# A change to a kernel

A Trainium2 kernel in raw Bass. Each change is traced through the code before it is run; then its result is given, and at the end why.

## The inputs

From the reference program:

~~~python
D_MODEL = 1024
BATCH = 1
SEQ = 256
DEPTH = 2
N_A_LAYERS = DEPTH // 2
N_B_LAYERS = DEPTH - N_A_LAYERS
CONV_WIDTH = 3
FFN_HIDDEN = -(-8 * D_MODEL // (3 * 256)) * 256
N_HEADS = 16
N_KV_GROUPS = 4
HEADS_PER_GROUP = N_HEADS // N_KV_GROUPS
HEAD_DIM = 64
L_CMP = 32
D_CMP = 16
L_SLC = 64
N_SEL = 16
WINDOW = 512
CMP_HIDDEN = 256
Q_BLOCK = 64
N_KV_SETS = 6
RMS_EPS = 1e-5
NEG_INF = -1e30
FORCE_BONUS = 1e4
DEPTH_2 = 1
ATTN_WIDTH = D_MODEL // 2
ATTN_HEAD_DIM = 64
N_ATTN_HEADS = ATTN_WIDTH // ATTN_HEAD_DIM
MLSTM_WIDTH = D_MODEL - ATTN_WIDTH
N_MLSTM_HEADS = 4
MLSTM_HEAD_DIM = MLSTM_WIDTH // N_MLSTM_HEADS
MLSTM_CHUNK = 64
CONV_WIDTH_2 = 4
DILATED_PATTERNS = ((128, 1), (512, 4), (2048, 16))
ATTN_BLOCK = 128
ATTN_SCALE = ATTN_HEAD_DIM ** -0.5
D_FF = ((8 * D_MODEL // 3 + 255) // 256) * 256
N_MOD = 6
RMS_EPS_2 = 1e-6
IN_COLS = sum(IN_SPLITS)
_drawn_inputs = setup_inputs
def setup_inputs(seed=0):
    out = dict(first_inputs(seed))
    for name, value in second_inputs(seed + 1).items():
        if name != "x":
            out[name + "_2"] = value
    return out
def setup_inputs(seed=0):
    import zlib
    import numpy as np
    out = dict(_drawn_inputs(seed))
    spreads = {}
    factors = {'kv_norm': 7.14,
     'cmp_pe_k': 8.0,
     'cmp_pe_v': 8.0,
     'b_norm': 8.0,
     'f_norm': 2.959,
     'g_mix_2': 4.337,
     'b_conv_2': 64.0,
     'b_igate_2': 200.0,
     'q_norm_g_2': 8.0,
     'k_norm_g_2': 8.0,
     'mlstm_norm_g_2': 19.65,
     'g_ffn_2': 4.078}
    for name, (base, spread) in spreads.items():
        noise = np.random.default_rng([zlib.crc32(name.encode()), seed]).standard_normal(out[name].shape)
        drawn = base * np.exp(spread * noise) if base else spread * noise
        out[name] = __import__('jax').numpy.asarray(drawn.astype(out[name].dtype))
    for name, factor in factors.items():
        out[name] = (out[name] * factor).astype(out[name].dtype)
    return out
~~~

## The kernel

This version passes the check below. Parts that the changes do not touch are left out, as marked.

~~~python
from contextlib import ExitStack
import concourse.bass as bass
from concourse import mybir
F32 = mybir.dt.float32
F32R = mybir.dt.float32r
ALU = mybir.AluOpType
ACT = mybir.ActivationFunctionType
AX_X = mybir.AxisListType.X
P = 128
T = 256
TT = T // P
D = 1024
KT = D // P
FFN = 2816
FT = FFN // P
NH, NG = 16, 4
HD = 64
NH2 = 8
# ... lines 19 to 32 left out
KV = F0 + FT
QG = KV + 6
WO = QG + 4
# ... lines 36 to 66 left out
def layer_kernel(nc, t, out, last_stage=7):
    ctx = ExitStack()
    def sb(name, shape, dt=F32, on=ctx):
        return on.enter_context(nc.sbuf_tensor(name, shape, dt))
# ... lines 71 to 76 left out
    opa_hi = sb("opa_hi", [P, KT, T], F32R)
    opa_lo = sb("opa_lo", [P, KT, T], F32R)
# ... lines 79 to 82 left out
    rstd = sb("rstd", [P, T])
    ident = sb("ident", [P, P])
    ones = sb("ones", [P, P])
# ... lines 86 to 89 left out
    mod = sb("mod", [P, 48])
# ... lines 91 to 105 left out
    gates = sb("gates", [P, TT, 48])
# ... lines 107 to 111 left out
    cmp_bias = sb("cmp_bias", [P, TT, NH, 16], on=over_c)
    over_c.close()
    comb = sb("comb", [16, 2, T])
    any_vis = sb("any_vis", [P, TT])
# ... lines 116 to 118 left out
    sel4 = sb("sel4", [NM, NM, P])
    small = sb("small", [P, 64])
    cfac = sb("cfac", [P, TT, NH])
    over = ExitStack()
    ada_acc = sb("ada_acc", [P, 6 * D], on=over)
    ada_raw = sb("ada_raw", [P, 2, 2, 512], on=over)
    over.close()
    over = ExitStack()
    qk_a = sb("qk_a", [P, KT, T], on=over)
    v_a = sb("v_a", [P, TT, 512], on=over)
    qk_m = sb("qk_m", [P, KT, T], on=over)
    v_m = sb("v_m", [P, TT, 512], on=over)
    og_s = sb("og_s", [P, NM, T], on=over)
    a_col = sb("a_col", [P, TT, NM], on=over)
    sb("pad_a", [P, 8192 - 7168 - 8], on=over)
    ctx.push(over)
    over_b = ExitStack()
    opb_hi = sb("opb_hi", [P, KT, T], F32R, on=over_b)
    opb_lo = sb("opb_lo", [P, KT, T], F32R, on=over_b)
    d_raw = sb("d_raw", [P, 2, 2, D], on=over_b)
    d_hi = sb("d_hi", [P, 2, D], F32R, on=over_b)
    d_lo = sb("d_lo", [P, 2, D], F32R, on=over_b)
    over_b.close()
    over_b = ExitStack()
    e_even = sb("e_even", [P, 2, 768], on=over_b)
    pt_buf = sb("pt_buf", [P, 1536], on=over_b)
    sb("pad_b", [P, 4096 - 3072], on=over_b)
    k_dup = sb("k_dup", [P, 2, NG, T], on=over_b)
    v_tok = sb("v_tok", [P, 2, TT, T], on=over_b)
    over_x = ExitStack()
    x_cmp = sb("x_cmp", [P, 2, NG, 288], on=over_x)
    over_x.close()
    e_odd = sb("e_odd", [P, 2, 768], on=over_b)
    c_tmp = sb("c_tmp", [P, 2 * T], on=over_b)
    sb("pad_x", [P, 2 * NG * 288 - 2 * 768 - 2 * T], on=over_b)
    over_x = ExitStack()
    b_cmp = sb("b_cmp", [P, 16, NG, 16], on=over_x)
    over_x.close()
    bias_h = sb("bias_h", [P, 2, 384], on=over_b)
# ... lines 158 to 161 left out
    w2_k = sb("w2_k", [P, 2, 2, HD], on=over_b)
    w2_v = sb("w2_v", [P, 2, HD], on=over_b)
    over_b.close()
    over_b = ExitStack()
# ... lines 166 to 180 left out
    ps = ctx.enter_context(nc.psum_tensor("ps", [P, 8, 512], F32))
# ... lines 182 to 192 left out
    g_done, g_evac = sem("g_done"), sem("g_evac")
    d_done, tail_done = sem("d_done"), sem("tail_done")
    opa_hi_made, opa_made = sem("opa_hi_made"), sem("opa_made")
    opb_hi_made, opb_made = sem("opb_hi_made"), sem("opb_made")
    csil_made = sem("csil_made")
    ada_added, ada_summed, mod_made = sem("ada_added"), sem("ada_summed"), sem("mod_made")
# ... lines 199 to 203 left out
    gu_made, gate_scaled, k_copied, r_turned = sem("gu_made"), sem("gate_scaled"), sem("k_copied"), sem("r_turned")
# ... lines 205 to 208 left out
    kc_done, kc_made = sem("kc_done"), sem("kc_made")
    gate_done, gate_exp, gate_turned, gates_made = (sem("gate_done"), sem("gate_exp"), sem("gate_turned"),
                                                    sem("gates_made"))
    cs_done, cs_shift, cs_exp, cs_made = sem("cs_done"), sem("cs_shift"), sem("cs_exp"), sem("cs_made")
    pct_done, pct_made = sem("pct_done"), sem("pct_made")
    bias_made = sem("bias_made")
    scored, shifted, exp_made, scaled = sem("scored"), sem("shifted"), sem("exp_made"), sem("scaled")
    pt_done, pt_copied, pv_done = sem("pt_done"), sem("pt_copied"), sem("pv_done")
# ... lines 217 to 231 left out
    def halves(ap):
        return ap.rearrange("p k (two n) -> p k two n", two=2)
    def pair(bank, n=T):
        return ps[:, bank, 0:2 * n].rearrange("p (a n) -> p a n", a=2)
# ... lines 236 to 242 stand in the diff
        return g_raw[:, slot, :, :].rearrange("p k n -> p (k n)").rearrange("p (l n) -> p l n", l=16)
    def par_col(name, i=0, n=1):
        return par[:, ROWS[name] + i:ROWS[name] + i + n]
    def raw_step(g):
        c = CHUNK_OF[g]
        return raw_cols(c % 2, g % 2, CHUNKS[c][0] == "pair")
    def raw_cols(slot, half, paired):
        if paired:
            return halves(g_raw[:, slot, :, :])[:, :, :, half * P:(half + 1) * P]
        return g_raw[:, slot, :, half * 256:(half + 1) * 256]
    def part_view(parts, g, paired):
        return halves(parts[:, g % 2, :, :]) if paired else parts[:, g % 2, :, :]
    def mod_col(i):
        return mod[:, i:i + 1]
    q_t = ybuf
    r_next = gu[:, 0, 0, :]
    r_sq = gu[:, 0, 1, :]
    pct = gu[:, 0, :, :]
# ... lines 261 to 269 stand in the diff
    def norm_index(n):
        return n if n < 5 else n - 1
    def e_of(h):
        return (e_even if h // 2 % 2 else e_odd)[:, h % 2, :]
    SOFTMAX = ((1, 0, 0, 256), (1, 1, 256, 256), (0, 0, 512, 128), (0, 1, 640, 128))
    PT_NSA = 3 * NH // 2
    def c4(ap):
        return ap.rearrange("p (x n) -> p x n", n=16)
    A_FILL = {"n0": 0, "n1": 1, "n2": 2, "attn": 3, "n5": 4, "mix": 5, "n6": 6}
    B_FILL = {"b": 4, "n3": 12}
    def piece_ready(eng, n, j):
        if n == 0:
            eng.wait_ge(x_loaded[j // 2], 16)
        elif n in (1, 3, 6):
            eng.wait_ge(g_evac, evacs({1: AO, 3: WO, 6: MO}[n] + j))
# ... lines 285 to 302 left out
        for first, n, w in ((BG, 4, t["a_w_in"][0]), (AO, 4, t["a_w_out"][0]), (KV, 6, t["w_kv"]),
                            (QG, 4, t["b_w_qg"][0]), (WO, 4, t["b_w_o"][0]),
                            (MX, 14, t["w_in_2"][0]), (MO, 4, t["w_out_2"][0])):
# ... lines 306 to 426 left out
        for a, lo, w in ((1, 0, 256), (0, 256, 128)):
# ... lines 428 to 450 left out
        for lo, w in ((0, 256), (256, 128)):
# ... lines 452 to 493 left out
    def _(act):
        def split_g(g):
            if g >= glimit:
                return
            c = CHUNK_OF[g]
            act.wait_ge(g_loaded[c % 2], 32 * (c // 2 + 1))
            if g >= 2:
                act.wait_ge(g_done, g - 1)
            paired = CHUNKS[c][0] == "pair"
            act.activation(part_view(g_hi, g, paired), raw_step(g), ACT.Copy).then_inc(g_hi_made, 1)
        def gained_hi(n, j, buf, signal, gain, first=0):
# ... lines 505 to 590 left out
        for h, made in ((0, first_hi), (1, g_hi_made)):
            ks = slice(4 * h, 4 * h + 4)
# ... lines 593 to 601 left out
        for i in range(8):
            act.wait_ge(g_done, CV + i + 1)
            if i >= 2:
                act.wait_ge(g_evac, i - 1)
            act.activation(gu[:, i % 2, 0, :], ps[:, gbank(CV + i), 0:T], ACT.Copy).then_inc(c_copied, 1)
            if i >= 1:
                split_g(CV + i + 2)
        act.activation(csil[:, :], par_col("c_2", 0, 8), ACT.Silu).then_inc(csil_made, 1)
        act.wait_ge(side_loaded, 64)
        act.activation(qg_hi[:, :, :], qg_raw[:, :, :], ACT.Copy).then_inc(side_hi, 1)
        act.activation(if_hi[:, :, 0:NM], if_raw[:, :, 0:NM], ACT.Copy)
        act.activation(if_hi[:, :, 32:36], if_raw[:, :, NM:2 * NM], ACT.Copy).then_inc(side_hi, 1)
        for s in range(4):
            split_g(BG + s + 2)
            act.wait_ge(g_evac, BG + s + 1)
            act.activation(opb_hi[:, 2 * s:2 * s + 2, :], ybuf[:, 2 * s:2 * s + 2, :], ACT.Copy).then_inc(opb_hi_made, 1)
# ... lines 618 to 620 left out
        if last_stage >= 3:
# ... lines 622 to 630 left out
            def pad_copies(s):
                act.wait_ge(g_evac, evacs(KV + s))
                act.wait_ge(pad_made, 2)
                tiles = kv_tiles(s)
                x = x_cmp[:, s, :, :].rearrange("p (t two) n -> p t two n", two=2)
                act.activation(x[0:HD, :, 0, 0:T], tiles[0:HD], ACT.Copy)
                act.activation(x[HD:P, :, 0, 0:T - 1], tiles[0:HD, :, 1:T], ACT.Copy).then_inc(kv_copied, 1)
            def key_copies(s):
                act.wait_ge(g_evac, evacs(KV + s))
                tiles = kv_tiles(s)
                k = k_dup[:, (s - 2) // 2, :, :].rearrange("p (t two) n -> p t two n", two=2)
                act.activation(k[0:HD, :, 0, :], tiles[0:HD], ACT.Copy)
                act.activation(k[HD:P, :, 0, :], tiles[0:HD], ACT.Copy).then_inc(kv_copied, 1)
# ... lines 644 to 652 left out
            split_g(QG)
            split_g(QG + 1)
            act.wait_ge(cmp_hid_done, 2)
            for a in range(2):
                src = ps[:, 1, a * 64:(a + 1) * 64].rearrange("p (g n) -> p g n", g=NG)
                act.activation(vrep[:, a, :].rearrange("p (g h n) -> p g h n", g=NG, h=4),
                               src.unsqueeze(2).to_broadcast([P, NG, 4, 16]), ACT.Silu).then_inc(cmp_hid_silu, 1)
            act.wait_ge(gate_scaled, 1)
# ... lines 661 to 667 stand in the diff
                for a, b, lo, w in SOFTMAX:
                    x = e_of(h)[:, lo:lo + w]
                    i = 4 * e + 2 * a + b
                    last = act.activation(x, x, ACT.Exp, bias=nmax[:, j % 2, i:i + 1], scale=-1.0,
                                          accum_out=zsum[:, j % 2, i:i + 1])
# ... lines 673 to 683 stand in the diff
                if 1 <= j < NH // 2 + 1:
                    for q in range(3):
# ... lines 686 to 698 stand in the diff
        if last_stage >= 5:
            for j in range(4):
                squares(4, j)
            act.wait_ge(ms_made, 1)
            act.activation(r_next, r_next, ACT.Sqrt, scale=1.0 / D).then_inc(rms_made, 1)
            act.activation(rstd[:, :], rstd[:, :], ACT.Sqrt).then_inc(rms_made, 1)
            hi_of_y([(opa_hi, opa_hi_made, Y_BASE[5], 0)])
            def evac_values(s):
# ... lines 707 to 709 left out
                act.activation(v[:, :, n * T:(n + 1) * T], pair(gbank(MX + s)), ACT.Copy).then_inc(act_evac, 1)
            def evac_conv(s):
# ... lines 712 to 715 left out
                act.activation(zpad[:, :, 4:T + 4], pair(gbank(MX + s)), ACT.Copy).then_inc(act_evac, 1)
            def tap_conv(s):
                act.wait_ge(act_evac, s - 3)
                for a in range(2):
                    i = 2 * ((s - 5) // 2) + a
                    act.activation(qk_m[:, i, :], zpad[:, a, 1:T + 1], ACT.Identity, scale=par_col("w_conv_2", i),
                                   bias=par_col("b_conv_2", i)).then_inc(conv_tapped, 1)
# ... lines 723 to 726 left out
            def head_squares(s):
                b = MX_COLS[s]
                act.wait_ge(g_evac, evacs(MX + s))
# ... lines 730 to 735 left out
            def head_root(s):
# ... lines 737 to 739 left out
                act.activation(y, y, ACT.Exp, scale=-0.5).then_inc(qk_root, 1)
            def dil_exps(p):
                for e in range(2):
                    act.wait_ge(shifted, NH + 2 * p + e + 1)
# ... lines 744 to 747 left out
            def dil_copies(p):
                act.wait_ge(pt_done, PT_NSA + 2 * p + 1)
                if p >= 1:
                    act.wait_ge(pv_done, NH + 2 * p)
                act.activation(pt_dil[:, 0:512], ps[:, 2, :], ACT.Copy).then_inc(pt_copied, 1)
                act.wait_ge(pt_done, PT_NSA + 2 * p + 2)
                act.activation(pt_dil[:, 512:768], ps[:, 3, 0:T], ACT.Copy).then_inc(pt_copied, 1)
            def dil_out(p):
                act.wait_ge(pv_done, NH + 2 * p + 2)
                act.activation(dil_hi[:, p, :], ps[:, 3, T:2 * T], ACT.Copy).then_inc(opa_hi_made, 1)
# ... lines 758 to 861 left out
    def _(dve):
        links = [0]
        def own(ins):
            links[0] += 1
            ins.then_inc(dve_own, 1)
            dve.wait_ge(dve_own, links[0])
        def split_g(g):
            if g >= glimit:
                return
            paired = CHUNKS[CHUNK_OF[g]][0] == "pair"
            dve.wait_ge(g_hi_made, g + 1)
            dve.tensor_tensor(part_view(g_lo, g, paired), raw_step(g), part_view(g_hi, g, paired).bitcast(F32),
                              ALU.subtract).then_inc(g_lo_made, 1)
        def add_squares(n, pieces=(1, 2, 3)):
            for j in pieces:
                dve.wait_ge(sq_made, 4 * norm_index(n) + j + 1)
                ins = dve.tensor_tensor(ybuf[:, 0:2, :], ybuf[:, 0:2, :], ybuf[:, 2 * j:2 * j + 2, :], ALU.add)
# ... lines 879 to 882 left out
        def norm_parts(scale, fills):
            for hi, lo, hi_signal, hi0, lo_signal, gain, bias in fills:
# ... lines 885 to 889 left out
                for k in range(KT):
# ... lines 891 to 894 left out
                    if bias is None:
                        ins = dve.tensor_tensor(lo[:, k, :], ybuf[:, k, :], h, ALU.subtract)
                    else:
                        ins = dve.scalar_tensor_tensor(out=lo[:, k, :], in0=ybuf[:, k, :], scalar=mod_col(bias + k),
                                                       in1=h, op0=ALU.add, op1=ALU.subtract)
                    ins.then_inc(lo_signal, 1)
        def gained_lo(j, hi, lo, hi_signal, hi0, lo_signal, gain, first=0):
            for k in (2 * j, 2 * j + 1):
                dve.wait_ge(hi_signal, hi0 + k + 1)
                dve.scalar_tensor_tensor(out=lo[:, k, :], in0=xres[:, k, :], scalar=par_col(gain, first + k),
                                         in1=hi[:, k, :].bitcast(F32), op0=ALU.mult,
                                         op1=ALU.subtract).then_inc(lo_signal, 1)
# ... lines 907 to 911 left out
        def split_d(dslot, slot, n, j):
            dve.wait_ge(d_hi_made, n)
            dve.tensor_tensor(d_lo[:, dslot, :], d_raw[:, slot, j, :], d_hi[:, dslot, :].bitcast(F32),
                              ALU.subtract).then_inc(d_lo_made, 1)
        def ada_pair(f, i, q):
            m0 = 24 * f + q
            dve.wait_ge(ada_loaded[q % 2], i * 32 + 16 * (m0 // 2 + 1))
            acc = ada_acc[:, bass.ds(i * 512 + 3072 * f, 512)]
            for half in range(2):
                k, raw = 2 * q + half, ada_raw[:, q % 2, half, :]
                if k == 0:
                    ins = dve.tensor_scalar(acc, raw, csil[:, 0:1], None, ALU.mult)
                else:
                    dve.wait_ge(ada_added, i * 8 + 48 * f + k)
                    ins = dve.scalar_tensor_tensor(out=acc, in0=raw, scalar=csil[:, k:k + 1], in1=acc,
# ... lines 927 to 935 stand in the diff
        def ffn(f, norm, fill=None, gain=None, bias=None, follow=None):
            g0, d0, c0, dc0 = FFNS[f], FT * f, CHUNK_OF[FFNS[f]], FT // 2 * f
            def step(i, r, tail=False, ahead=False, first=False):
                s4 = i * 4
                g, u = gu[:, r % 2, 0, :], gu[:, r % 2, 1, :]
                if f < 2:
                    dve.wait_ge(g_done, s4 + (g0 + r + 1))
                    dve.tensor_tensor(gu[:, r % 2, :, :], pair(gbank(g0 + r)),
                                      rstd[:, :].unsqueeze(1).to_broadcast([P, 2, T]), ALU.mult).then_inc(gu_made, 1)
# ... lines 945 to 950 left out
                if not tail and not ahead:
                    c = c0 + (r + 2) // 2
                    dve.wait_ge(g_hi_made, s4 + (g0 + r + 3))
                    dve.tensor_tensor(part_view(g_lo, g0 + r, True), raw_cols(c % 2, r % 2, True),
                                      part_view(g_hi, g0 + r, True).bitcast(F32), ALU.subtract).then_inc(g_lo_made, 1)
                dve.wait_ge(hid_hi_made, s4 + (d0 + r + 1))
                dve.tensor_tensor(hid_lo[:, r % 2, :], u, hid_hi[:, r % 2, :].bitcast(F32),
                                  ALU.subtract).then_inc(hid_lo_made, 1)
# ... lines 959 to 979 left out
            if f == 1:
                dve.wait_ge(mod_made, 1)
# ... lines 982 to 990 left out
            for j in range(4):
# ... lines 992 to 1001 left out
                for k in (2 * j, 2 * j + 1):
                    ins = dve.scalar_tensor_tensor(out=xres[:, k, :], in0=pair(j)[:, k % 2, :], scalar=mod_col(40 + k),
# ... lines 1004 to 1011 left out
        for h, hi, lo in ((0, first_hi, first_lo), (1, g_hi_made, g_lo_made)):
            ks = slice(4 * h, 4 * h + 4)
# ... lines 1014 to 1039 left out
        for i in range(2):
            c = slice(32 * i, 32 * i + NM)
            ins = dve.tensor_tensor(if_lo[:, :, c], if_raw[:, :, NM * i:NM * i + NM], if_hi[:, :, c].bitcast(F32),
# ... lines 1043 to 1073 left out
        if last_stage >= 3:
# ... lines 1075 to 1078 left out
            dve.memset(x_cmp[HD:P, :, :, 255:256], 0.0).then_inc(pad_made, 1)
# ... lines 1080 to 1083 left out
            def cmp_blocks(w):
                pe = par_col("cmp_pe_v" if w else "cmp_pe_k", 0, 16)
                for q in range(2):
                    x = x_cmp[:, w, :, 16 * q:16 * q + 256].rearrange("p g (n l two) -> p l g n two", l=8, two=2)
                    e = pe[:, 8 * q:8 * q + 8].unsqueeze(2).unsqueeze(3).to_broadcast([P, 8, NG, 16])
                    dve.tensor_tensor(b_cmp[:, 8 * q:8 * q + 8, :, :], x[:, :, :, :, 0], e, ALU.add).then_inc(b_cmp_made, 1)
            for s in range(6):
                g = KV + s
                dve.wait_ge(g_done, g + 1)
                tiles = pair(gbank(g))
# ... lines 1094 to 1100 left out
                else:
# ... lines 1102 to 1109 left out
                    else:
                        k = k_dup[:, (s - 2) // 2, :, :].rearrange("p (t two) n -> p t two n", two=2)
                        dve.tensor_copy(k[0:HD, :, 1, :], kv[HD:P])
                        dve.tensor_copy(k[HD:P, :, 1, :], kv[HD:P]).then_inc(k_copied, 1)
# ... lines 1114 to 1124 left out
                if s >= 4:
                    split_g(QG + s - 4)
                    ada_pair(0, 5, s - 2)
            def evac_q(s):
                g = QG + s
                dve.wait_ge(g_done, g + 1)
                evac(dve.scalar_tensor_tensor(out=q_t[:, 2 * s:2 * s + 2, :], in0=pair(gbank(g)), scalar=HD ** -0.5,
                                              in1=r_both, op0=ALU.mult, op1=ALU.mult), g)
# ... lines 1133 to 1143 stand in the diff
            dve.wait_ge(consts, c_block1)
# ... lines 1145 to 1159 stand in the diff
                f = fac[:, s, i0:i0 + 4]
                own(dve.reciprocal(f, zsum[:, s, i0:i0 + 4]))
                f4 = f.rearrange("p (a b) -> p a b", a=TT)
                own(dve.tensor_tensor(f4, f4, gates[:, :, 3 * h + 1:3 * h + 3], ALU.mult))
                for a, b, lo, w in SOFTMAX:
                    x = e_of(h)[:, lo:lo + w]
                    i = i0 + 2 * a + b
                    last = dve.tensor_scalar(x, x, fac[:, s, i:i + 1], None, ALU.mult)
                last.then_inc(scaled, 1)
            def shift(h):
                dve.wait_ge(scored, h + 1)
                dve.wait_ge(bias_made, h + 1)
                for a, b, lo, w in SOFTMAX:
                    i = 4 * (h % 2) + 2 * a + b
                    src = ps[:, 2 * (h % 2) + (1 - a), b * w:(b + 1) * w]
                    bias = bias_h[:, h % 2, 0:256] if a else bias_h[:, h % 2, 256:384]
# ... lines 1176 to 1214 stand in the diff
        if last_stage >= 5:
            total = gu[:, 1, :, :]
            for j in range(1, 4):
                dve.wait_ge(sq_made, 4 * 4 + j + 1)
                ins = dve.tensor_tensor(total, ybuf[:, 0:2, :] if j == 1 else total, ybuf[:, 2 * j:2 * j + 2, :], ALU.add)
                if j < 3:
                    own(ins)
# ... lines 1222 to 1226 left out
            dve.scalar_tensor_tensor(out=r_next, in0=rstd[:, :], scalar=1e-6 * D, in1=ps[:, 0, T:2 * T],
                                     op0=ALU.mult, op1=ALU.add).then_inc(ms_made, 1)
# ... lines 1229 to 1235 left out
            def scale_residual(s):
                for k in (2 * s, 2 * s + 1):
                    ins = dve.scalar_tensor_tensor(out=xres[:, k, :], in0=xres[:, k, :],
# ... lines 1239 to 1241 left out
            def scale_heads(s):
                dve.wait_ge(qk_root, s + (3 if s < 2 else 5))
                for k in (2 * MX_COLS[s], 2 * MX_COLS[s] + 1):
                    ins = dve.scalar_tensor_tensor(out=qk_a[:, k, :], in0=qk_a[:, k, :],
# ... lines 1246 to 1248 left out
            def gate_rows():
# ... lines 1250 to 1257 left out
                dve.tensor_tensor(rows[:, 6, :], rows[:, 2, :], rows[:, 4, :], ALU.add).then_inc(rows_made, 1)
            def dil_shift(p):
                dve.wait_ge(consts, c_dil)
                for e in range(2):
                    dve.wait_ge(scored, NH + 2 * p + e + 1)
# ... lines 1263 to 1267 left out
            def dil_normalize(p):
                for e in range(2):
                    dve.wait_ge(exp_made, NH + 2 * p + e + 1)
# ... lines 1271 to 1285 left out
            def conv(n):
                for w in (1, 2, 3):
                    for a in range(2):
# ... lines 1289 to 1293 left out
                        ins = dve.scalar_tensor_tensor(out=qk_m[:, i, :], in0=zpad[:, a, 1 + w:T + 1 + w],
# ... lines 1295 to 1365 left out
        if last_stage >= 6:
# ... lines 1367 to 1392 left out
            for m in range(NM):
# ... lines 1394 to 1396 left out
                dve.tensor_tensor(opa_lo[:, 4 + m, :], mix[:, m, :], opa_hi[:, 4 + m, :].bitcast(F32),
                                  ALU.subtract).then_inc(opa_made, 1)
            for s in range(4):
                dve.wait_ge(g_done, MO + s + 1)
                for a in range(2):
                    k = 2 * s + a
                    ins = dve.scalar_tensor_tensor(out=xres[:, k, :], in0=pair(gbank(MO + s))[:, a, :],
# ... lines 1404 to 1413 left out
    def _(pe):
        def g_step(g, hi, lo, ready, tokens_out=False, waited=False, ks=range(KT), first_half=None):
            slot = g % 2
            b = gbank(g)
            if not waited and ks[0] == 0:
                pe.wait_ge(g_hi_made, g + 1)
                pe.wait_ge(g_lo_made, g + 1)
                if g >= 4:
                    g_free(g - 4)
            for k in ks:
                ready(k)
                if first_half is not None:
                    hi, lo = first_half if k < 4 else (opa_hi, opa_lo)
                for a in range(2):
                    for n, (w, x) in enumerate(((g_hi, hi), (g_hi, lo), (g_lo, hi))):
                        wt, xt = w[:, slot, k, :], x[:, k, :]
                        st = dict(start=(k == 0 and a == 0 and n == 0), stop=(k == KT - 1 and n == 2),
                                  skip_group_check=True)
                        if tokens_out:
                            mm = pe.matmul(pair(b)[:, a, :], xt[:, a * P:(a + 1) * P], wt, **st)
                        else:
                            mm = pe.matmul(pair(b)[:, a, :], wt[:, a * P:(a + 1) * P], xt, **st)
            if ks[-1] == KT - 1:
                mm.then_inc(g_done, 1)
        def g_free(g):
            for f, first in enumerate(FFNS):
                if first <= g < first + FT:
                    pe.wait_ge(hid_made, FT * f + g - first + 1)
# ... lines 1442 to 1445 left out
            pe.wait_ge(g_evac, evacs(g))
        def no_wait(k):
            pass
        def filled(signal, before, per=1):
            return lambda k: pe.wait_ge(signal, before + k // per + 1)
        def a_filled(fill):
            return filled(opa_made, 8 * A_FILL[fill])
        def sum_squares(n):
            pe.wait_ge(sq_added, norm_index(n) + 1)
            for k in (0, 1, 6, 7) if n == 6 else (0, 1):
                if k == 6:
                    pe.wait_ge(sq_made, 4 * norm_index(n) + 4)
                mm = pe.matmul(ps[:, 0, 0:T], ones[:, :], ybuf[:, k, :], start=(k == 0), stop=(k == (7 if n == 6 else 1)))
# ... lines 1459 to 1467 stand in the diff
            pe.wait_ge(consts, c_gain)
            for k in range(KT):
                if k % 2 == 0:
                    pe.wait_ge(sq_made, 4 * 4 + k // 2 + 1)
                pe.matmul(ps[:, 0, T:2 * T], gain_sq[:, k, :], ybuf[:, k, :], start=(k == 0), stop=(k == KT - 1),
                          skip_group_check=True)
            pe.wait_ge(sq_added, 5)
            for k in range(2):
                mm = pe.matmul(ps[:, 0, 0:T], ones[:, :], gu[:, 1, k, :], start=False, stop=(k == 1),
                               skip_group_check=True)
            mm.then_inc(ss_done, 1)
        def ffn(f, norm, hi, lo, ready):
# ... lines 1480 to 1483 left out
            g_step(g0 + 1, hi, lo, no_wait)
# ... lines 1485 to 1498 left out
            def both(i, r, s):
# ... lines 1500 to 1505 left out
                g_step(g0 + r + 2, hi, lo, no_wait, waited=True)
# ... lines 1507 to 1515 left out
        def first_ready(k):
# ... lines 1517 to 1522 left out
            pe.wait_ge(opa_made, k + 1)
        for s in range(8):
            g_step(CV + s, opa_hi, opa_lo, first_ready if s == 0 else no_wait, waited=s == 0)
            if s == 0:
                sum_squares(0)
        for s in range(4):
            g_step(BG + s, opa_hi, opa_lo, no_wait)
# ... lines 1530 to 1533 left out
        if last_stage >= 3:
# ... lines 1535 to 1543 left out
            for s in range(6):
                g_step(KV + s, opa_hi, opa_lo, a_filled("n2") if s == 0 else no_wait, tokens_out=s in (3, 5))
                if s == 1:
                    sum_squares(2)
                if s == 2:
                    pe.wait_ge(g_evac, evacs(KV))
                    for a in range(TT):
                        mm = pe.transpose(ps[:, 1, a * P:(a + 1) * P], rstd[:, a * P:(a + 1) * P], ident[:, :])
# ... lines 1552 to 1564 stand in the diff
                for a, w in ((1, 256), (0, 128)):
                    for e in range(2):
                        lo = HD * e
                        mm = pe.matmul(ps[:, 2 * e + (1 - a), 0:2 * w].rearrange("p (b n) -> p b n", b=2),
                                       q_t[lo:lo + HD, j, a * P:(a + 1) * P], k_dup[lo:lo + HD, :, j // 2, 0:w],
                                       start=True, stop=True)
                        if a == 0:
# ... lines 1572 to 1627 stand in the diff
                        for e in range(2):
                            pe.matmul(ps[HD * e:HD * e + HD, 7, s * P:T], v_tok[:, b, s, v:v + HD],
                                      pt_buf[:, (2 * e + b) * 384 + 256 * s:(2 * e + b) * 384 + 256 + 128 * s],
                                      start=(b == 0 and s == 0), stop=False, skip_group_check=True)
# ... lines 1632 to 1655 stand in the diff
            both_squares()
            pe.wait_ge(consts, c_comb)
            for a, lo, w in ((1, 0, 256), (0, 256, 128)):
                for i, r in ((0, 4), (1, 16)):
# ... lines 1660 to 1662 left out
            ada_sum(1, 0, 20)
# ... lines 1664 to 1678 left out
            def dil_scores(p):
# ... lines 1680 to 1685 left out
                else:
                    pe.wait_ge(shifted, NH + 2 * p)
# ... lines 1688 to 1694 left out
            def dil_turn(p):
# ... lines 1696 to 1699 left out
                else:
                    pe.wait_ge(pt_copied, PT_NSA + 2 * p)
                    pe.wait_ge(opa_made, 8 * A_FILL["mix"] + p)
                for e in range(2):
                    pe.wait_ge(scaled, NH + 2 * p + e + 1)
                    x = e_dil[:, 2 * (p % 2) + e, :]
                    for n, lo in enumerate((256, 0, P)):
                        i = 3 * e + n
                        mm = pe.transpose(ps[:, 2 + i // 4, i % 4 * P:(i % 4 + 1) * P], x[:, lo:lo + P], ident[:, :])
                        if i in (3, 5):
                            mm.then_inc(pt_done, 1)
            def dil_values(p):
                pe.wait_ge(pt_copied, PT_NSA + 2 * p + 2)
# ... lines 1713 to 1849 left out
~~~

## The check

Each version is built for the chip and then run in the instruction-level simulator with its race detector on. The run must end, and the outputs must be finite and agree with the reference within bounds. A version can fail by a data race, a semaphore race, a deadlock, NaN or inf, wrong values, a read of memory that it has not written, or a refusal by the build. The simulator fills memory that was never written with NaN and refuses most reads of bytes that still belong to an earlier tile.

## Change 1, to the kernel above

~~~diff
--- before.py
+++ after.py
@@ -236,7 +236,7 @@
     def evacs(g):
         return g + 1 - FT * sum(g >= f + FT for f in FFNS) - max(0, min(MO - MX_ACT, g + 1 - MX_ACT))
     def gbank(g):
-        return 4 + g % 4
+        return 6 if g in (QG + 2, QG + 3, WO) else 4 + g % 4
     def token_view(tile):
         return tile[:, :, :].rearrange("p k t -> p (k t)").rearrange("p (a d) -> p a d", a=TT)
     def w1_view(slot):
@@ -261,9 +261,11 @@
     gate_row = gu[0:48, 0, 0, :]
     vrep = gu[:, 1, :, :]
     r_col = small[:, 10:12]
-    ctmp = c_tmp[:, :]
+    def c_half(q):
+        return c_tmp[:, q * T:(q + 1) * T]
     blk16 = small[:, 0:8]
-    cmax = small[:, 16:48]
+    def c_max(q):
+        return small[:, 16 + 16 * q:32 + 16 * q]
     def kv_tiles(s):
         return gu[:, s % 4 // 2 if s >= 2 else s, :, :]
     q_gain = small[:, 8:9]
@@ -661,7 +663,6 @@
             act.activation(gate_row, gate_row, ACT.Exp, scale=-1.0).then_inc(gate_exp, 1)
             split_g(QG + 2)
             split_g(QG + 3)
-            split_g(WO)
             def exps(j, e):
                 h = 2 * j + e
                 act.wait_ge(shifted, h + 1)
@@ -673,11 +674,18 @@
                 last.then_inc(exp_made, 1)
             exps(0, 0)
             exps(0, 1)
-            act.wait_ge(cs_shift, 1)
-            act.activation(ctmp, ctmp, ACT.Exp).then_inc(cs_exp, 1)
+            def compressed_exp(q):
+                act.wait_ge(cs_shift, q + 1)
+                act.activation(c_half(q), c_half(q), ACT.Exp).then_inc(cs_exp, 1)
+            def compressed_copy(q):
+                act.wait_ge(pct_done, q + 1)
+                act.activation(pct[:, q, :], ps[:, 6 if q else 7, 0:T], ACT.Copy).then_inc(pct_made, 1)
+            compressed_exp(0)
             for j in range(1, NH // 2 + 2):
                 if j < NH // 2:
                     exps(j, 0)
+                if j == 5:
+                    compressed_exp(1)
                 if j >= 2:
                     act.wait_ge(pv_done, 2 * j - 2)
                     act.activation(opa_hi[:, j - 2, :], ps[:, 7, 0:T], ACT.Copy).then_inc(opa_hi_made, 1)
@@ -686,13 +694,17 @@
                         act.wait_ge(pt_done, 3 * j - 2 + q)
                         if q == 0 and j >= 2:
                             act.wait_ge(pv_done, 2 * j - 2)
-                        act.activation(pt_buf[:, 512 * q:512 * q + 512], ps[:, 4 + q, :], ACT.Copy).then_inc(pt_copied, 1)
+                        act.activation(pt_buf[:, 512 * q:512 * q + 512], ps[:, 4 + q % 2, :], ACT.Copy).then_inc(pt_copied, 1)
                 if j < NH // 2:
                     exps(j, 1)
                 if j == 1:
-                    act.wait_ge(pct_done, 1)
-                    act.activation(pct[:, :, :].rearrange("p a n -> p (a n)"), ps[:, 7, :], ACT.Copy).then_inc(pct_made, 1)
-            split_g(WO + 1)
+                    compressed_copy(0)
+                if j == 3:
+                    split_g(WO)
+                if j == 5:
+                    compressed_copy(1)
+                if j == 8:
+                    split_g(WO + 1)
             product_and_gained(WO, 3, opb_hi, opb_hi_made, "f_norm", 8)
         if last_stage >= 4:
             ffn(1)
@@ -927,9 +939,9 @@
                                                    op0=ALU.mult, op1=ALU.add)
                 ins.then_inc(ada_added, 1)
         def make_mod(half):
-            n, b = 24 * half, (1, 3)[half]
+            n, b, at = 24 * half, (7, 3)[half], (384, 0)[half]
             dve.wait_ge(ada_summed, half + 1)
-            own(dve.tensor_tensor(mod[:, n:n + 24], ps[:, b, n:n + 24], par_col("b_ada_2", n, 24), ALU.add))
+            own(dve.tensor_tensor(mod[:, n:n + 24], ps[:, b, at + n:at + n + 24], par_col("b_ada_2", n, 24), ALU.add))
             dve.scalar_tensor_tensor(out=gmod[:, 8 * half:8 * half + 8], in0=mod[:, n + 8:n + 16], scalar=1.0,
                                      in1=par_col("g_ffn_2" if half else "g_mix_2", 0, 8),
                                      op0=ALU.add, op1=ALU.mult).then_inc(mod_made, 1)
@@ -1133,11 +1145,11 @@
             evac_q(0)
             dve.wait_ge(kv_copied, 4)
             dve.wait_ge(gate_done, 1)
-            dve.tensor_tensor(gate_row, ps[0:48, 3, 0:T], rstd[0:48, :], ALU.mult).then_inc(gate_scaled, 1)
+            dve.tensor_tensor(gate_row, ps[0:48, 6, 0:T], rstd[0:48, :], ALU.mult).then_inc(gate_scaled, 1)
             split_g(QG + 2)
             evac_q(1)
             dve.wait_ge(gate_turned, 1)
-            own(dve.tensor_copy(gates[:, :, :], ps[:, 3, 256:352].rearrange("p (a n) -> p a n", a=TT)))
+            own(dve.tensor_copy(gates[:, :, :], ps[:, 6, 256:352].rearrange("p (a n) -> p a n", a=TT)))
             own(dve.tensor_scalar(gates[:, :, :], gates[:, :, :], 1.0, None, ALU.add))
             dve.reciprocal(gates[:, :, :], gates[:, :, :]).then_inc(gates_made, 1)
             dve.wait_ge(kc_done, 1)
@@ -1145,15 +1157,11 @@
             dve.wait_ge(kc_zeroed, 1)
             for b in range(2):
                 dve.tensor_copy(kc_blk[HD * b:HD * b + HD, :, b, :],
-                                ps[HD * b:HD * b + HD, 2, 0:64].rearrange("p (g n) -> p g n", g=NG)).then_inc(kc_made, 1)
+                                ps[HD * b:HD * b + HD, 7, 0:64].rearrange("p (g n) -> p g n", g=NG)).then_inc(kc_made, 1)
             for half in range(2):
-                v = ps[:, 2, HD * (1 + half):HD * (2 + half)].unsqueeze(1).to_broadcast([P, 8, HD])
+                v = ps[:, 7, HD * (1 + half):HD * (2 + half)].unsqueeze(1).to_broadcast([P, 8, HD])
                 dve.tensor_tensor(vc_blk[:, 8 * half:8 * half + 8, :], v, blk16.unsqueeze(2).to_broadcast([P, 8, HD]),
                                   ALU.mult).then_inc(kc_made, 1)
-            split_g(QG + 3)
-            make_mod(0)
-            evac_q(2)
-            split_g(WO)
             def normalize(h):
                 s, i0 = h // 2 % 2, 4 * (h % 2)
                 dve.wait_ge(exp_made, h + 1)
@@ -1176,39 +1184,59 @@
                     last = dve.tensor_tensor_reduce(e_of(h)[:, lo:lo + w], src, bias, -1.0, 3.0e38,
                                                     ALU.add, ALU.min, nmax[:, h // 2 % 2, i:i + 1])
                 last.then_inc(shifted, 1)
+            def compressed_shift(q):
+                x = c_half(q)
+                dve.wait_ge(cs_done, q + 1)
+                own(dve.tensor_tensor(x.rearrange("p (a h n) -> p a h n", a=TT, n=16),
+                                      ps[:, 6 if q else 4, 0:T].rearrange("p (a h n) -> p a h n", a=TT, n=16),
+                                      cmp_bias[:, :, NH2 * q:NH2 * q + NH2, :], ALU.add))
+                own(dve.tensor_reduce(c_max(q), c4(x), AX_X, ALU.max))
+                dve.tensor_tensor(c4(x), c4(x), c_max(q).unsqueeze(2).to_broadcast([P, 16, 16]),
+                                  ALU.subtract).then_inc(cs_shift, 1)
+            def compressed_factors(q):
+                x = c_half(q)
+                dve.wait_ge(cs_exp, q + 1)
+                own(dve.tensor_reduce(c_max(q), c4(x), AX_X, ALU.add))
+                own(dve.reciprocal(c_max(q), c_max(q)))
+                f = cfac[:, q, :]
+                f2 = f.rearrange("p (a h) -> p a h", a=TT)
+                gate0 = gates[:, :, :].rearrange("p a (h b) -> p a h b", b=3)[:, :, NH2 * q:NH2 * q + NH2, 0]
+                own(dve.tensor_tensor(f2, c_max(q).rearrange("p (a h) -> p a h", a=TT), gate0, ALU.mult))
+                own(dve.tensor_tensor(f2, f2, any_vis[:, :].unsqueeze(2).to_broadcast([P, TT, NH2]), ALU.mult))
+                dve.tensor_tensor(c4(x), c4(x), f.unsqueeze(2).to_broadcast([P, 16, 16]), ALU.mult).then_inc(cs_made, 1)
             shift(0)
             shift(1)
+            compressed_shift(0)
+            dve.wait_ge(gates_made, 1)
             normalize(0)
             normalize(1)
-            evac_q(3)
-            dve.wait_ge(cs_done, 1)
-            own(dve.tensor_tensor(ctmp, ps[:, 4, :], cmp_bias[:, :, :, :].rearrange("p a h n -> p (a h n)"), ALU.add))
-            own(dve.tensor_reduce(cmax, c4(ctmp), AX_X, ALU.max))
-            dve.tensor_tensor(c4(ctmp), c4(ctmp), cmax.unsqueeze(2).to_broadcast([P, 32, 16]),
-                              ALU.subtract).then_inc(cs_shift, 1)
             shift(2)
             shift(3)
-            dve.wait_ge(cs_exp, 1)
-            own(dve.tensor_reduce(cmax, c4(ctmp), AX_X, ALU.add))
-            own(dve.reciprocal(cmax, cmax))
-            dve.wait_ge(gates_made, 1)
-            gate0 = gates[:, :, :].rearrange("p a (h b) -> p a h b", b=3)[:, :, :, 0]
-            own(dve.tensor_tensor(cfac[:, :, :], cmax.rearrange("p (a h) -> p a h", a=TT), gate0, ALU.mult))
-            own(dve.tensor_tensor(cfac[:, :, :], cfac[:, :, :], any_vis[:, :].unsqueeze(2).to_broadcast([P, TT, NH]),
-                                  ALU.mult))
-            f = cfac[:, :, :].rearrange("p a h -> p (a h)")
-            dve.tensor_tensor(c4(ctmp), c4(ctmp), f.unsqueeze(2).to_broadcast([P, 32, 16]), ALU.mult).then_inc(cs_made, 1)
+            compressed_factors(0)
+            split_g(QG + 3)
             for j in range(2, NH // 2 + 2):
                 for e in range(2):
                     if j < NH // 2 + 1:
                         normalize(2 * j - 2 + e)
+                    if j == 4 and e == 0:
+                        evac_q(3)
                     if j < NH // 2:
                         shift(2 * j + e)
-                if j >= 2:
-                    dve.wait_ge(opa_hi_made, 8 * A_FILL["attn"] + j - 1)
-                    dve.tensor_tensor(opa_lo[:, j - 2, :], ps[:, 7, 0:T],
-                                      opa_hi[:, j - 2, :].bitcast(F32), ALU.subtract).then_inc(opa_made, 1)
-            split_g(WO + 1)
+                    if j == 2 and e == 0:
+                        evac_q(2)
+                    if j == 5 and e == 0:
+                        compressed_factors(1)
+                if j == 3:
+                    split_g(WO)
+                if j == 4:
+                    compressed_shift(1)
+                if j == 7:
+                    make_mod(0)
+                if j == 8:
+                    split_g(WO + 1)
+                dve.wait_ge(opa_hi_made, 8 * A_FILL["attn"] + j - 1)
+                dve.tensor_tensor(opa_lo[:, j - 2, :], ps[:, 7, 0:T],
+                                  opa_hi[:, j - 2, :].bitcast(F32), ALU.subtract).then_inc(opa_made, 1)
             add_product(WO, opb_hi, opb_lo, opb_hi_made, B_FILL["n3"], opb_made, "f_norm", 8)
         if last_stage >= 4:
             ffn(1, 3)
@@ -1459,9 +1487,9 @@
             mm.then_inc(ss_done, 1)
         def ada_sum(half, first=0, n=24):
             pe.wait_ge(ada_added, 48 * half + 2 * (first + n))
-            b = (1, 3)[half]
+            b, at = (7, 3)[half], (384, 0)[half]
             for c in range(24 * half + first, 24 * half + first + n):
-                mm = pe.matmul(ps[:, b, c:c + 1], ada_acc[:, c * P:(c + 1) * P], ones[:, 0:1], start=True, stop=True)
+                mm = pe.matmul(ps[:, b, at + c:at + c + 1], ada_acc[:, c * P:(c + 1) * P], ones[:, 0:1], start=True, stop=True)
             if first + n == 24:
                 mm.then_inc(ada_summed, 1)
         def both_squares():
@@ -1552,13 +1580,18 @@
                     mm.then_inc(r_turned, 1)
                 if s in (3, 5):
                     cmp_hidden((s - 3) // 2)
-            def compressed_scores(tiles):
-                for j in tiles:
+            def compressed_scores(q):
+                for j in range(4 * q, 4 * q + 4):
                     for a in range(TT):
-                        at = (a * NH + 2 * j) * 16
-                        mm = pe.matmul(ps[:, 4, at:at + 32], q_t[:, j, a * P:(a + 1) * P],
+                        at = (a * NH2 + 2 * (j - 4 * q)) * 16
+                        mm = pe.matmul(ps[:, 6 if q else 4, at:at + 32], q_t[:, j, a * P:(a + 1) * P],
                                        kc_blk[:, j // 2, :, :].rearrange("p b n -> p (b n)"), start=True, stop=True)
-                return mm
+                mm.then_inc(cs_done, 1)
+            def compressed_turn(q):
+                pe.wait_ge(cs_made, q + 1)
+                for a in range(TT):
+                    mm = pe.transpose(ps[:, 6 if q else 7, a * P:(a + 1) * P], c_half(q)[:, a * P:(a + 1) * P], ident[:, :])
+                mm.then_inc(pct_done, 1)
             def scores(j):
                 if j >= 1:
                     pe.wait_ge(shifted, 2 * j)
@@ -1572,56 +1605,68 @@
                             mm.then_inc(scored, 1)
             g_step(QG, opb_hi, opb_lo, filled(opb_made, B_FILL["b"]))
             pe.wait_ge(side_lo, 2)
+            pe.wait_ge(g_evac, evacs(KV + 4))
             for k in range(KT):
                 for n, (w, x) in enumerate(((qg_hi, opb_hi), (qg_hi, opb_lo), (qg_lo, opb_hi))):
-                    mm = pe.matmul(ps[0:48, 3, 0:T], w[:, k, :], x[:, k, :],
+                    mm = pe.matmul(ps[0:48, 6, 0:T], w[:, k, :], x[:, k, :],
                                    start=(k == 0 and n == 0), stop=(k == KT - 1 and n == 2))
             mm.then_inc(gate_done, 1)
             g_step(QG + 1, opb_hi, opb_lo, no_wait)
-            pe.wait_ge(gate_exp, 1)
-            for a in range(TT):
-                mm = pe.transpose(ps[:, 3, 256 + 48 * a:304 + 48 * a], gate_row[:, a * P:(a + 1) * P], ident[0:48, 0:48])
-            mm.then_inc(gate_turned, 1)
+            pe.wait_ge(g_evac, evacs(KV + 5))
             pe.wait_ge(cmp_hid_silu, 3)
             pe.wait_ge(w2_loaded, 48)
             for a in range(2):
-                pe.matmul(ps[:, 2, 0:64], w2_k[:, a, :, :].rearrange("p w n -> p (w n)"),
+                pe.matmul(ps[:, 7, 0:64], w2_k[:, a, :, :].rearrange("p w n -> p (w n)"),
                           hid_cmp[:, 0, a, :, :].rearrange("p g n -> p (g n)"), start=(a == 0), stop=(a == 1))
             for half in range(2):
                 for a in range(2):
-                    mm = pe.matmul(ps[:, 2, HD * (1 + half):HD * (2 + half)], vrep[:, a, half * P:(half + 1) * P],
+                    mm = pe.matmul(ps[:, 7, HD * (1 + half):HD * (2 + half)], vrep[:, a, half * P:(half + 1) * P],
                                    w2_v[:, a, :], start=(a == 0), stop=(a == 1))
             mm.then_inc(kc_done, 1)
-            ada_sum(0)
-            g_step(QG + 2, opb_hi, opb_lo, no_wait)
-            pe.wait_ge(kc_made, 2)
+            pe.wait_ge(gate_exp, 1)
+            for a in range(TT):
+                mm = pe.transpose(ps[:, 6, 256 + 48 * a:304 + 48 * a], gate_row[:, a * P:(a + 1) * P], ident[0:48, 0:48])
+            mm.then_inc(gate_turned, 1)
+            scores(0)
+            pe.wait_ge(kc_made, 4)
             pe.wait_ge(g_evac, evacs(QG + 1))
-            compressed_scores(range(4))
-            pe.wait_ge(kc_made, 4)
-            pe.wait_ge(gates_made, 1)
-            pe.wait_ge(mod_made, 1)
-            scores(0)
-            g_step(QG + 3, opb_hi, opb_lo, no_wait)
-            pe.wait_ge(g_evac, evacs(QG + 3))
-            compressed_scores(range(4, 8)).then_inc(cs_done, 1)
-            def turn(j):
-                for e in range(2):
-                    pe.wait_ge(scaled, 2 * j + e + 1)
-                    x = e_of(2 * j + e)
-                    for b in range(2):
-                        for n, lo in enumerate((512 + b * P, b * 256, b * 256 + P)):
-                            i = (2 * e + b) * 3 + n
-                            if i % 4 == 0 and j >= 1:
-                                pe.wait_ge(pt_copied, 3 * j - 2 + i // 4)
-                            mm = pe.transpose(ps[:, 4 + i // 4, i % 4 * P:(i % 4 + 1) * P], x[:, lo:lo + P], ident[:, :])
-                            if i % 4 == 3:
-                                mm.then_inc(pt_done, 1)
+            compressed_scores(0)
+            def query_units(first, n):
+                for u in range(first, first + n):
+                    s, k = QG + 2 + u // KT, u % KT
+                    if u == 0:
+                        pe.wait_ge(gates_made, 1)
+                    if u == KT:
+                        pe.wait_ge(g_evac, evacs(QG + 2))
+                    g_step(s, opb_hi, opb_lo, no_wait, ks=range(k, k + 1))
+            def out_units(s, first, n):
+                for k in range(first, first + n):
+                    if s == 0 and k == 0:
+                        pe.wait_ge(pct_made, 2)
+                    if s == 1 and k == 0:
+                        pe.wait_ge(pt_copied, PT_NSA)
+                    g_step(WO + s, opa_hi, opa_lo, a_filled("attn"), ks=range(k, k + 1))
+            query_units(0, 4)
+            def turn(j, e):
+                pe.wait_ge(scaled, 2 * j + e + 1)
+                x = e_of(2 * j + e)
+                for b in range(2):
+                    for n, lo in enumerate((512 + b * P, b * 256, b * 256 + P)):
+                        i = (2 * e + b) * 3 + n
+                        q = i // 4
+                        if i % 4 == 0 and (j >= 1 or q == 2):
+                            pe.wait_ge(pt_copied, 3 * j + 1 if q == 2 else 3 * j - q)
+                        mm = pe.transpose(ps[:, 4 + q % 2, i % 4 * P:(i % 4 + 1) * P], x[:, lo:lo + P], ident[:, :])
+                        if i % 4 == 3:
+                            mm.then_inc(pt_done, 1)
             def values(j):
+                if j in (0, 4):
+                    pe.wait_ge(pct_made, 1 + j // 4)
+                if j >= 1:
+                    pe.wait_ge(opa_made, 8 * A_FILL["attn"] + j)
+                if 2 <= j < 6:
+                    ada_sum(0, 6 * (j - 2), 6)
                 pe.wait_ge(pt_copied, 3 * j + 3)
-                if j == 0:
-                    pe.wait_ge(pct_made, 1)
-                else:
-                    pe.wait_ge(opa_made, 8 * A_FILL["attn"] + j)
                 v = HD * (j // 2)
                 for b in range(2):
                     for s in range(2):
@@ -1632,24 +1677,58 @@
                 for e in range(2):
                     pe.matmul(ps[HD * e:HD * e + HD, 7, 0:T], vc_blk[:, 2 * j + e, :], pct[:, j // 4, :],
                               start=False, stop=True, skip_group_check=True).then_inc(pv_done, 1)
-            for j in range(NH // 2 + 1):
-                if j + 1 < NH // 2:
-                    scores(j + 1)
-                if j == 0:
-                    pe.wait_ge(cs_shift, 1)
-                if j == 1:
-                    pe.wait_ge(cs_made, 1)
-                    for q in range(2):
-                        for a in range(TT):
-                            mm = pe.transpose(ps[:, 7, (2 * q + a) * P:(2 * q + a + 1) * P],
-                                              ctmp[:, a * T + q * P:a * T + (q + 1) * P], ident[:, :])
-                    mm.then_inc(pct_done, 1)
-                if j >= 1:
-                    values(j - 1)
-                if j < NH // 2:
-                    turn(j)
-            for s in range(4):
-                g_step(WO + s, opa_hi, opa_lo, a_filled("attn") if s == 0 else no_wait)
+            scores(1)
+            pe.wait_ge(cs_shift, 1)
+            query_units(4, 2)
+            turn(0, 0)
+            query_units(6, 1)
+            turn(0, 1)
+            query_units(7, 1)
+            scores(2)
+            compressed_turn(0)
+            query_units(8, 2)
+            values(0)
+            query_units(10, 1)
+            turn(1, 0)
+            query_units(11, 1)
+            turn(1, 1)
+            scores(3)
+            query_units(12, 2)
+            values(1)
+            query_units(14, 1)
+            turn(2, 0)
+            query_units(15, 1)
+            turn(2, 1)
+            pe.wait_ge(g_evac, evacs(QG + 2))
+            scores(4)
+            values(2)
+            turn(3, 0)
+            pe.wait_ge(g_evac, evacs(QG + 3))
+            compressed_scores(1)
+            turn(3, 1)
+            scores(5)
+            values(3)
+            turn(4, 0)
+            turn(4, 1)
+            compressed_turn(1)
+            for j in (5, 6):
+                scores(j + 1)
+                values(j - 1)
+                turn(j, 0)
+                turn(j, 1)
+            out_units(0, 0, 2)
+            values(6)
+            out_units(0, 2, 1)
+            turn(7, 0)
+            out_units(0, 3, 1)
+            turn(7, 1)
+            out_units(0, 4, 3)
+            values(7)
+            out_units(1, 0, 7)
+            out_units(0, 7, 1)
+            out_units(1, 7, 1)
+            for s in (2, 3):
+                g_step(WO + s, opa_hi, opa_lo, no_wait)
         if last_stage >= 4:
             ffn(1, 3, opb_hi, opb_lo, filled(opb_made, B_FILL["n3"]))
         if last_stage >= 5:
~~~

### Trace

1. Hunks in order.
- `gbank`: QG+2, QG+3 and WO go to bank 6.
- `c_half`, `c_max`: `c_tmp` and `small[16:48]` are split in two.
- ACT: two compressed exps and copies. `pt_buf` copies read bank `4 + q % 2`. Splits of WO and WO+1 move into the loop.
- `make_mod(0)` and `ada_sum(0)`: bank 1 becomes bank 7, columns 384 to 407.
- DVE gates read bank 6; `kc_blk` and `vc_blk` read bank 7.
- DVE order: `compressed_shift/factors(q)`, `evac_q(2)`, `evac_q(3)`, `make_mod(0)` and the splits are placed among the heads.
- PE: gate projection in bank 6, kc in bank 7, compressed scores in 4 then 6, turned tiles in 7 then 6. Projections run as single-k units. `pe.wait_ge(mod_made, 1)` is gone.

2. Bank numbering. The new waits `evacs(KV + 4)` before bank 6 and `evacs(KV + 5)` before bank 7 fit QG % 4 = 0. So QG is in bank 4, QG+1 in 5, QG+2, QG+3 and WO in 6, WO+1 in 5, WO+2 in 6, WO+3 in 7.

3. Bank 6 in time. The gate matmuls finish, DVE reads them for `gate_scaled`, ACT signals `gate_exp`, and the transposes go to columns 256:352. QG+2 unit 0 waits `gates_made`. Unit 8 (QG+3) waits `evacs(QG + 2)`. `compressed_scores(1)` waits `evacs(QG + 3)`. `compressed_turn(1)` waits `cs_made` 2, which follows the DVE read. WO k=0 waits `pct_made` 2. Each handover has its line.

4. Banks 4 and 5. `compressed_scores(0)` waits `evacs(QG + 1)`, and `turn(0,0)` follows `cs_shift` 1. In `turn(0,1)`, i=8 gives q=2, bank 4, with wait `pt_copied` 1. For j=3, q=0 waits 9, q=1 waits 8, q=2 waits 10, matching three copies per j. WO+1 k=0 waits `pt_copied` 24 = PT_NSA. These are closed.

5. Does the interleaving deadlock?
- j=2: DVE does normalize(2), then shift(4) on scores(2), then `evac_q(2)`; QG+2 ended with unit 7, before scores(2). PE unit 8 then gets its evacuation.
- j=3: DVE `split_g(WO)` needs ACT's split, which follows exps(3,1) on `shifted` 8, already given. It also needs g_done of QG+2.
- j=4: `compressed_shift(1)` needs `cs_done` 2, after turn(3,0) on `scaled` 7 and `evac_q(3)`, both earlier on DVE.
- j=5: `compressed_factors(1)` needs `cs_exp` 2, after exps(5,0) on shift(10), issued before it; scores(5) supplies `scored` 11.
- j=8: ACT's split of WO+1 needs pv_done 14 and pt_done 24. PE reaches turn(7,1) with k=3 of WO, needing `opa_made` 4 of the fill, long given. Unit k=6 comes later and waits for DVE's j=8 end.
No cycle appears.

6. New compressed arithmetic. Columns are (a, h of 8, n) with `at = (a*8 + 2*(j-4q))*16`; for j=7, a=1 this is 224, and 32 columns end at 256. `c_max(1)` is `small[32:48]`, 16 values for 16 groups. `cfac[:, q, :]` has 16 entries; `gates` has heads 8q to 8q+7. After transposing block a, rows are (h, n) and columns are tokens, so `pct[:, q, :]` matches `pct[:, j // 4, :]`. Each same-engine read goes through `own` or the ACT round trip. The values agree.

7. `has_written` bits in bank 7. `ada_sum(0, 6*(j-2), 6)` sits before the values group's start matmul, and each of its matmuls has start and stop. Later starts clear bits, not data, as the Trainium skill's PSUM page says, so columns 384 to 407 keep their sums. The parts run for j=2..5, and first+n = 24 at j=5 raises `ada_summed`. The `ada_added` waits are 12, 24, 36, 48. No numerical fault here.

8. Who orders `make_mod(0)` against the rest of bank 7? It reads `ps[:, 7, 384:408]` on DVE at j=7 after `ada_summed` 1. PE raises that inside values(5), then goes on to `pt_copied` 18 and matmuls to `ps[HD*e:..., 7, ...]`. The old PE line `pe.wait_ge(mod_made, 1)` is removed.
Can another wait close it? values(5)'s `opa_made` wait (fill base + 5) was met by DVE's j=6 end, before `make_mod`. `pt_copied` 18 comes from ACT j=6 on pt_done 18, pv_done 10 and `shifted` 13; none depends on `make_mod`. In the other direction, `make_mod` follows normalize(13), whose exp_made 14 comes after ACT's copies for `pt_copied` 18. That permits values(5) to have begun, but DVE waits on no pv_done 12 until `opa_hi_made` further down.

9. So PE writes to bank 7, columns 0:256, all four quadrants, and the DVE read of the same bank are unordered. ACT's j=7 copy `opa_hi[:, 5, :]` from bank 7 starts at pv_done 12 and is also unordered with that read. The columns are disjoint, but the PSUM page gives bank × quadrant as the unit of collision, different addresses included, read against read too. Disjoint columns do not close it. values(6) is safe: it waits for `opa_made` base + 6, after `make_mod`.
Is overlap certain in time? No: four exps, normalize(13) and shift(15) separate `pt_copied` 18 from `make_mod`, so values(5) may already be over.

10. WO+2 in bank 6. `g_step(WO + 2)` calls `g_free(QG + 2)`, but the last tenant is WO. No printed PE line waits `evacs(WO)`. The remaining guard is `g_lo_made` WO+3, which helps only if `add_product` evacuates WO before splitting WO+2; its body is left out. This stays open and carries no verdict.

11. WO units. WO uses slot 0 and WO+1 slot 1; WO's k=7 precedes WO+1's k=7, so `g_done` rises in order. Each k waits for its own `opa_made` through `a_filled("attn")`.

12. Weighing. Deadlock, values and unwritten memory look closed. The fault met first is the bank 7 overlap of `make_mod(0)` with values(5) and with ACT's copy, possible rather than certain in time but unordered by any wait. The bank 6 reuse by WO+2 rests on an unseen body. The forecast is a reported data race on PSUM bank 7; the main chance of passing is that the detector judges by bytes or actual time.

Verdict before the run: it fails with a data race (chance of passing: 40 in 100).

### Result

The version failed with a data race.

~~~text
RaceCondition: Single-core race (core 0)
WRITE(e_even) without proper synchronization with prior op READ(opb_hi) which is PE instruction #2886, but this WRITE is only synchronized with PE instructions through #2880.
Prior Instruction I-5743 :  PE Matmult out=[dt.float32@ps_set+3328:[[4096, 128], [1, 256]]] in=[dt.float32r@opb_hi_set+1024:[[2048, 128], [1, 256]], dt.float32r@g_lo_set+1152:[[4096, 128], [1, 128]]] start_tensor_calc=False stop_tensor_calc=False tile_size=(128, 128) tile_position=(0, 0) 
Current Instruction I-2445 : DVE TENSOR_TENSOR_REDUCE_ADD_MIN out=[dt.float32@e_even_set+1024:[[1536, 128], [1, 256]], dt.float32@nmax_set+15:[[16, 128], [1, 1]]] in=[dt.float32@ps_set+1280:[[4096, 128], [1, 256]], dt.float32@bias_h_set+384:[[768, 128], [1, 256]], 300000000000000000000000000000000000000, -1] isa_opcode=174 verify=True op_name=TENSOR_TENSOR_REDUCE_ADD_MIN rd1_en=True subdim=0 shape=CustomDveShape.TTSS imm2=0.0 row=1 perf_max=0 stateful=False 
~~~

## Trying a fix

The write is `shift(3)`: `e_even` column 768 + 256 = 1024, `nmax` 8 + 4 + 3 = 15, `ps` column 1280, `bias_h` column 384. The read is `query_units(4, 2)`: `opb_hi` column 1024 is k=4, `ps` column 3328 is bank 6, and `g_lo` column 1152 is slot 0, so QG+2. `e_even` and `pt_buf` fill columns 0 to 3071 of the space where `opb_hi` and `opb_lo` hold 4096. `scores(1)` releases `shift(2)` and `shift(3)`, but the change issues unit 4 and all later units after it; `shift(2)` touched only k 0 to 2, already read by units 0 to 3. This fix puts all sixteen units before `scores(1)`; gating single writers would leave the exponentials and `pt_buf` copies. For that, DVE must split QG+3 and evacuate QG+2 before `shift(2)`. The remaining interleaving stays. Steps 8 to 10 also left handovers of banks 7 and 6 without a printed wait; both get one.

~~~diff
--- before.py
+++ after.py
@@ -1209,10 +1209,11 @@
             compressed_shift(0)
             dve.wait_ge(gates_made, 1)
+            split_g(QG + 3)
             normalize(0)
             normalize(1)
+            evac_q(2)
             shift(2)
             shift(3)
             compressed_factors(0)
-            split_g(QG + 3)
             for j in range(2, NH // 2 + 2):
                 for e in range(2):
@@ -1223,6 +1224,4 @@
                     if j < NH // 2:
                         shift(2 * j + e)
-                    if j == 2 and e == 0:
-                        evac_q(2)
                     if j == 5 and e == 0:
                         compressed_factors(1)
@@ -1647,5 +1646,5 @@
                         pe.wait_ge(pt_copied, PT_NSA)
                     g_step(WO + s, opa_hi, opa_lo, a_filled("attn"), ks=range(k, k + 1))
-            query_units(0, 4)
+            query_units(0, 8)
             def turn(j, e):
                 pe.wait_ge(scaled, 2 * j + e + 1)
@@ -1667,4 +1666,6 @@
                 if 2 <= j < 6:
                     ada_sum(0, 6 * (j - 2), 6)
+                if j == 5:
+                    pe.wait_ge(mod_made, 1)
                 pe.wait_ge(pt_copied, 3 * j + 3)
                 v = HD * (j // 2)
@@ -1678,25 +1679,17 @@
                     pe.matmul(ps[HD * e:HD * e + HD, 7, 0:T], vc_blk[:, 2 * j + e, :], pct[:, j // 4, :],
                               start=False, stop=True, skip_group_check=True).then_inc(pv_done, 1)
+            pe.wait_ge(cs_shift, 1)
+            turn(0, 0)
+            query_units(8, 8)
             scores(1)
-            pe.wait_ge(cs_shift, 1)
-            query_units(4, 2)
-            turn(0, 0)
-            query_units(6, 1)
             turn(0, 1)
-            query_units(7, 1)
             scores(2)
             compressed_turn(0)
-            query_units(8, 2)
             values(0)
-            query_units(10, 1)
             turn(1, 0)
-            query_units(11, 1)
             turn(1, 1)
             scores(3)
-            query_units(12, 2)
             values(1)
-            query_units(14, 1)
             turn(2, 0)
-            query_units(15, 1)
             turn(2, 1)
             pe.wait_ge(g_evac, evacs(QG + 2))
@@ -1728,4 +1721,5 @@
             out_units(0, 7, 1)
             out_units(1, 7, 1)
+            pe.wait_ge(g_evac, evacs(WO))
             for s in (2, 3):
                 g_step(WO + s, opa_hi, opa_lo, no_wait)
~~~

Every `opb_hi` and `opb_lo` read now precedes `scored` 3, which stands before `shift(2)`, the exponentials and, through `shifted` 3, the `pt_buf` copies. `turn(0, 0)` needs only `scaled` 1, and `evac_q(2)` needs nothing after unit 7. `make_mod(0)` needs nothing from `values(5)`, so its wait can be met. The main risk is a hidden fault: `cmp_bias` shares space released by `over_c`, `compressed_shift(1)` reads it late, and the code that fills `comb` is left out. Chance of passing: 64 in 100.

The patched version passed the check.

The run confirms the new order; not run on a chip. It cures the fault. Of the query units' interleaving only `turn(0, 0)` is left; that of the output units, the compressed halves and `ada_sum` stays. "Gating single writers would leave the exponentials and `pt_buf` copies" is false: gating `shift(2)` on the last query unit also gates them, but in the failing version's order `turn(0, 1)`'s `pt_copied` wait would then deadlock. "`make_mod(0)` needs nothing from `values(5)`" is false too: it needs `ada_summed`, which `values(5)` raises before its new wait, so there is still no deadlock. `evacs(WO)` rests on left-out lines. Neither added wait was tested alone.

## Why change 1 failed

Buffers opened at one base of the `over_b` stacks share bytes, so an overwrite needs a wait that covers the last read; the code and the message give this rule. Before the change, `scores(1)` stood after `g_step(QG + 3, ...)`, and that order protected the reads. In the failing version `scores(2)` waits `shifted` 4, so QG+3 reads overwritten tiles k=0 to 5 and a chip would compute wrong queries too.

The trace in hindsight. The outcome was reached by a wrong cause: steps 8 and 9 blamed bank 7. No step laid out the `over_b` stacks.

Step 6, "The values agree", is false: `q_t` tiles 6 and 7 come from QG+3, which reads overwritten `opb_hi`. Step 12 is false where it counts values among what looks closed, and in "The fault met first is the bank 7 overlap": `shift(3)`, before the DVE loop, is met first.

The missing order in bank 7 recounts correctly, but that fault was not run to a report. The patched version closes it with PE's wait for `mod_made` in `values(5)`. Step 10 rested on left-out lines; the patched version adds a wait for `evacs(WO)`.

To carry over. When reads of a buffer are moved later among other work, list every buffer that the allocation stacks place on its bytes, and check that each write to those bytes still waits, itself or through a chain of waits, for the last read of what it overwrites.
